# A change to a kernel

A Trainium2 kernel in raw Bass. Each change is traced through the code before it is run; then its result is given, and at the end why.

## The inputs

From the reference program:

~~~python
D_MODEL = 1024
BATCH = 1
SEQ = 512
DEPTH = 2
HEAD_DIM = 64
SWA_HEADS = 6
SWA_KV_HEADS = 2
SWA_GROUP = SWA_HEADS // SWA_KV_HEADS
WINDOW = 128
POOL_WINDOWS = (2, 4, 8, 16)
POOL_GROUP_DIM = 64
POOL_DIM = POOL_GROUP_DIM * len(POOL_WINDOWS)
MLA_HEADS = 6
Q_LORA = 256
KV_LORA = 128
QK_NOPE = 64
QK_ROPE = 32
V_HEAD = 64
QK_HEAD = QK_NOPE + QK_ROPE
ROPE_THETA = 10000.0
Q_BLOCK = 128
N_BUCKETS = 32
MAX_DISTANCE = 128
SWA_Q_DIM = SWA_HEADS * HEAD_DIM
SWA_KV_DIM = SWA_KV_HEADS * HEAD_DIM
MLA_OUT_DIM = MLA_HEADS * V_HEAD
IN_SPLITS = (SWA_Q_DIM, SWA_KV_DIM, SWA_KV_DIM, POOL_DIM, Q_LORA, KV_LORA, QK_ROPE)
IN_DIM = sum(IN_SPLITS)
MIX_DIM = SWA_Q_DIM + POOL_DIM + MLA_OUT_DIM
D_FF = -(-8 * D_MODEL // (3 * 256)) * 256
EPS = 1e-6
CHUNK = 64
MEM_LEN = 256
N_MIXERS = 2
N_A = (DEPTH + 1) // 2
N_B = DEPTH // 2
D_LRU = D_MODEL // 2
LRU_BLOCKS = 8
LRU_BLK = D_LRU // LRU_BLOCKS
CONV_WIDTH = 4
LRU_C = 8.0
FOX_HEADS = 8
FOX_HD = 64
XA_HEADS = 4
XA_HD = 128
def setup_inputs(seed=0):
    out = dict(first_inputs(seed))
    for name, value in second_inputs(seed + 1).items():
        if name != "x":
            out[name + "_2"] = value
    return out
def setup_inputs(seed=0):
    import zlib
    import numpy as np
    out = dict(_drawn_inputs(seed))
    spreads = {}
    factors = {'attn_norm': 3.745,
     'swa_q_gain': 8.0,
     'swa_k_gain': 8.0,
     'swa_sinks': 64.0,
     'pool_scale': 4.257,
     'mla_q_a_gain': 8.0,
     'mla_kv_a_gain': 8.0,
     'mla_q_nope_gain': 8.0,
     'mla_q_rope_gain': 8.0,
     'mla_k_nope_gain': 8.0,
     'mla_k_rope_gain': 8.0,
     'ffn_norm': 2.681,
     'norm_mix_2': 2.982,
     'norm_mem_2': 8.0,
     'xa_q_gain_2': 8.0,
     'xa_k_gain_2': 8.0,
     'b_rgate_2': 26.231,
     'b_igate_2': 27.16,
     'fox_q_gain_2': 22.379,
     'fox_k_gain_2': 24.426,
     'norm_mlp_2': 3.879,
     'conv_b_2': 3.029}
    for name, (base, spread) in spreads.items():
        noise = np.random.default_rng([zlib.crc32(name.encode()), seed]).standard_normal(out[name].shape)
        drawn = base * np.exp(spread * noise) if base else spread * noise
        out[name] = __import__('jax').numpy.asarray(drawn.astype(out[name].dtype))
    for name, factor in factors.items():
        out[name] = (out[name] * factor).astype(out[name].dtype)
    return out
~~~

## The kernel

This version passes the check below. Parts that the changes do not touch are left out, as marked.

~~~python
from contextlib import ExitStack
import numpy as np
import concourse.bass as bass
from concourse import mybir
F32 = mybir.dt.float32
F32R = mybir.dt.float32r
I32 = mybir.dt.int32
ALU = mybir.AluOpType
ACT = mybir.ActivationFunctionType
AX_X = mybir.AxisListType.X
P = 128
D = 1024
T = 512
KT = D // P
TB = T // P
M_MEM = 256
# ... lines 17 to 26 left out
XA_SCALE = 128 ** -0.5
# ... lines 28 to 31 left out
BLOCKS = 16
# ... lines 33 to 36 left out
def _columns():
    at = 0
# ... lines 39 to 71 left out
C_IDENT, C_ONES, C_MASKT, C_MASKQ, C_GATHER, C_SPREAD = 0, 128, 256, 384, 512, 768
N_SPREAD = 10
# ... lines 74 to 77 left out
class Count:
    def __init__(self, sem, kept):
        self.sem, self.n, self.i, self.per = sem, 0, None, 0
        kept.append(self)
    def at(self, k=0):
        if self.i is None or self.per == 0:
            return self.n + k
        return self.i * self.per + (self.n - self.per + k)
    def up(self, k=1):
        self.n += k
        return self.at()
class Emptying:
    def __init__(self, count, u):
        self.sem, self.count, self.u = count.sem, count, u
    def up(self):
        return self.count.at(self.u + 1)
# ... lines 94 to 101 left out
    def emptied(self, b, u=0):
        return self.f[b].at(u + 1)
    def empties(self, b, u=0):
        return Emptying(self.f[b], u)
    def close(self, uses):
        for b, n in uses.items():
            self.r[b].n += n
            self.f[b].n += n
def repeat(eng, kept, times, body, once=()):
    before = [c.n for c in kept]
# ... lines 112 to 120 left out
        assert all(c.n - s == k for c, s, k in zip(kept, start, per))
    for c, s, k in zip(kept, start, per):
        c.n, c.i, c.per = s + k * (times - 1), None, 0
USES_IN_A = {0: 6, 1: 6, 2: 6, 3: 6, 4: 1, 5: 1, 6: 2, 7: 2}
# ... lines 125 to 130 stand in the diff
    def __init__(self, kind, name, heads, per_unit, rows, scale, tile0, place, kidx):
        self.kind, self.name, self.heads, self.per_unit = kind, name, heads, per_unit
        self.rows, self.scale, self.tile0, self.place, self.kidx = rows, scale, tile0, place, kidx
        self.units = heads // per_unit
# ... lines 135 to 153 left out
    def tile(self, h):
        return self.tile0 + (h if self.name == "xa" else h // 2)
# ... lines 156 to 171 left out
XA = Mixer("full", "xa", 4, 1, 128, XA_SCALE, 4, 1, 0)
def build(nc, a):
    with ExitStack() as ctx:
        def sem(name):
            return ctx.enter_context(nc.semaphore(name))
        X_AT, H_AT, A_AT = 0, 16384, 49152
        RAW_AT, HL_AT, P_AT = 139264, 155648, 188416
# ... lines 179 to 188 left out
        wh = [view(f"wh{s}", HL_AT + s * 16384, [BLOCKS, P], F32R) for s in range(2)]
        wl = [view(f"wl{s}", HL_AT + s * 16384 + 8192, [BLOCKS, P], F32R) for s in range(2)]
# ... lines 191 to 202 left out
        nt = keep("nt", [3, T])
# ... lines 204 to 250 left out
        M_AT, O_AT = A_AT, A_AT + 32768
# ... lines 252 to 268 left out
        up = view("up", O_AT + 40960, [2, T])
# ... lines 270 to 273 left out
        memh = view("memh", M_AT + 16384, [KT, 2, M_MEM], F32R)
        ru = view("ru", O_AT, [4, T])
        rg = view("rg", O_AT + 8192, [4, T])
        rxq = view("rxq", O_AT + 16384, [4, T])
        rxk = view("rxk", O_AT + 24576, [4, M_MEM])
        rxv = view("rxv", O_AT + 28672, [2, T])
        uc = view("uc", O_AT + 32768, [4, T])
        ra = view("ra", O_AT + 40960, [4, T])
        rth = view("rth", O_AT + 49152, [4, T])
        uch = view("uch", O_AT + 40960, [4, 2, T], F32R)
# ... lines 284 to 302 left out
        ps = [ctx.enter_context(nc.psum_tensor(f"ps{b}", [P, T], F32)) for b in range(8)]
# ... lines 304 to 310 left out
        free = [sem(f"free{b}") for b in range(8)]
        ld_x = [sem(f"ld_x{i}") for i in range(KT // 2)]
# ... lines 313 to 328 left out
        mem_ready = sem("mem_ready")
        sq_ready, sq_used = sem("sq_ready"), sem("sq_used")
        lat_ready = sem("lat_ready")
        pool_ready = sem("pool_ready")
# ... lines 333 to 338 stand in the diff
        mixed_ready = sem("mixed_ready")
        fz_ready, fl_ready, fc_ready = sem("fz_ready"), sem("fl_ready"), sem("fc_ready")
        uc_ready, gelu_ready, gates_ready = sem("uc_ready"), sem("gelu_ready"), sem("gates_ready")
        one_plus, sqrt_ready = sem("one_plus"), sem("sqrt_ready")
        layers = ["A", "A", "R", "F"]
        def norm_after(l, place):
            if place == "mixer":
                return f"ffn{l}" if layers[l] == "A" else f"mlp{l - 2}"
            if l + 1 == len(layers):
                return None
            return f"attn{l + 1}" if layers[l + 1] == "A" else f"mix{l + 1 - 2}"
# ... lines 350 to 365 left out
        def _(sp):
# ... lines 367 to 371 left out
            def weights(arr, n, nblk, first=0):
                nonlocal g
                slot0 = g % 2
                def one(c, s):
                    if split.n >= 2:
                        sp.wait_ge(w_ready, split.at(-1))
# ... lines 378 to 392 left out
            def side_loads(l, kind):
                if l:
                    sp.wait_ge(h_ready, rows.at())
# ... lines 396 to 471 left out
            sp.wait_ge(st_out, 16 * KT)
        @block.gpsimd
        def _(pool):
# ... lines 475 to 480 left out
            def split(s, nblk, first=False, slot_done=None, early=False):
                full[s].n += 16
                pool.wait_ge(raw_full[s], full[s].at())
                if slot_done is not None:
                    pool.wait_ge(ready[slot_done], bk.filled(slot_done, -1))
                elif not first:
                    pool.wait_ge(w_used, used.at())
# ... lines 488 to 505 left out
                else:
                    high(0)
                    high(1)
                    pool.wait_ge(hi_done, hi.at(-1))
                    low(0).then_inc(hi_done, 1)
                    low(1).then_inc(hi_done, 1)
                    pool.wait_ge(hi_done, hi.at())
# ... lines 513 to 517 left out
            mixo = Count(mix_out, kept)
            mixs = Count(mixed_ready, kept)
# ... lines 520 to 522 left out
            def split_all(n, nblk, slot_done=None):
# ... lines 524 to 536 left out
                pool.wait_ge(w_ready, split_out.at())
            def tt(out, in0, in1, op):
                pool.tensor_tensor(out, in0, in1, op).then_inc(hi_done, 1)
                pool.wait_ge(hi_done, hi.up())
            def tsc(out, in0, scale=1.0):
                pool.tensor_scalar(out, in0, scale, 1.0, ALU.mult, ALU.mult).then_inc(hi_done, 1)
                pool.wait_ge(hi_done, hi.up())
            def windows(l):
# ... lines 545 to 550 left out
                for j in range(2):
                    u_j, t0, t1 = up[:, j, :], win[:, 0, :], win[:, 1, :]
# ... lines 553 to 565 left out
            def mixed(rows, k, src=None):
                if src is None:
                    src = sq[rows, mixo.n % 2, :]
                    pool.wait_ge(mix_out, mixo.up())
                tsc(act[rows, k, 0, :], src)
                pool.tensor_tensor(act[rows, k, 1, :], src, act[rows, k, 0, :].bitcast(F32),
                                   ALU.subtract).then_inc(mixed_ready, 1)
                pool.wait_ge(mixed_ready, mixs.up())
            def prep(m, u):
                pool.wait_ge(hi_ready, qkh.up())
                s, sk = m.slot(u), m.kslot(u)
                n = m.nkeys()
                tt(ql[s][:, :], t[:, 0, :], qh[s][:, :].bitcast(F32), ALU.subtract)
                for r, (k_hi, k_lo) in key_parts(m, u):
                    tt(k_lo[r, 0:n], t[r, 1, 0:n], k_hi[r, 0:n].bitcast(F32), ALU.subtract)
                pool.sem_inc(qk_ready, 1)
# ... lines 582 to 588 left out
            def attention(m, nxt=None, chunk_at=None, recurrence=False, second_at=None, slot_done=None):
                prep(m, 1)
                for hd in range(m.heads + 2):
                    if m.starts(hd):
                        prep(m, m.starts(hd))
                    if m.name == "xa":
                        if hd >= 2:
                            mixed(m.vrow(hd - 2), m.tile(hd - 2))
# ... lines 597 to 602 left out
                    if m.name == "mla" and hd == m.heads:
                        for j in range(2):
                            mixed(slice(0, P), 3 + j, up[:, j, :])
                    if hd >= 2 and m.name != "xa":
                        mixed(m.vrow(hd - 2), m.tile(hd - 2))
# ... lines 608 to 614 stand in the diff
                n_in, nblk = segs[s]
                n_out = segs[s + 1][0]
                split_all(n_in, nblk)
                if kind == "A":
                    bk.close(USES_IN_A)
                    prep(SWA, 0)
# ... lines 621 to 623 left out
                elif kind == "R":
                    bk.close(USES_IN_R)
                    prep(XA, 0)
# ... lines 627 to 649 left out
        def _(pe):
# ... lines 651 to 658 left out
            ucr = Count(uc_ready, kept)
# ... lines 660 to 668 left out
            def passes(out, w_hi, w_lo, v_hi, v_lo, start, stop):
                nonlocal fresh
                first = pe.matmul(out, w_hi, v_hi, start=start, stop=False)
                if fresh:
                    first.then_inc(w_used, 1)
                    fresh = False
                pe.matmul(out, w_hi, v_lo, start=False, stop=False)
                return pe.matmul(out, w_lo, v_hi, start=False, stop=stop)
            def chunk():
                nonlocal g, fresh
                if g == 0:
                    pe.wait_ge(half_ready, wr.up())
                else:
                    pe.wait_ge(w_ready, wr.up())
                g += 1
                fresh = True
                return (g - 1) % 2
            def tile(b, s, blk, n, v, wait=None, start=True, stop=True, off=0):
                for k in range(n):
                    if wait is not None:
                        pe.wait_ge(wait.sem, wait.up())
                    hi, lo = v(k + off, 0), v(k + off, 1)
                    last = passes(ps[b][:, 0:hi.shape[-1]], wh[s][:, blk + k, :], wl[s][:, blk + k, :],
                                  hi, lo, start and k == 0, stop and k == n - 1)
                return last
            def lead_pair(b0, b1, s):
                for j, b in enumerate((b0, b1)):
                    if j and g == 1:
                        pe.wait_ge(w_ready, wr.at())
# ... lines 698 to 704 left out
                for j, b in enumerate((b0, b1)):
                    last = passes(ps[b][:, :], wh[s][:, 8 * j + k, :], wl[s][:, 8 * j + k, :], h[:, k, 0, :], h[:, k, 1, :],
                                  False, True)
                    last.then_inc(ready[b], 1)
            def token_major(b, s, src, tb, width, col=0):
                per = width // P
                cols = slice(tb * P, (tb + 1) * P)
                nonlocal fresh
                for k in range(KT):
                    w_hi = wh[s][:, k * per:(k + 1) * per, :].rearrange("p b n -> p (b n)")
                    w_lo = wl[s][:, k * per:(k + 1) * per, :].rearrange("p b n -> p (b n)")
                    last = passes(ps[b][:, col:col + width], src[:, k, 0, cols], src[:, k, 1, cols],
                                  w_hi, w_lo, k == 0, k == KT - 1)
                return last
            def h_rows(k, half):
                return h[:, k, half, :]
            def norm_sums(tokens):
                pe.wait_ge(free[7], bk.emptied(7, -1))
                pe.matmul(ps[7][:, :], ones[:, :], ssq[:, :], start=True, stop=True).then_inc(ready[7], 1)
                if tokens:
                    pe.wait_ge(free[6], bk.emptied(6, -1))
                    for b in range(TB):
                        last = pe.matmul(ps[6][:, b:b + 1], ssq[:, b * P:(b + 1) * P], ones[:, 0:1],
                                         start=True, stop=True)
                    last.then_inc(ready[6], 1)
            def gathered(kind, idx, rows, b, n, start, stop, width=T):
                pe.wait_ge(sq_ready, sqr.up())
                w0 = 32 - 2 * idx
                w = width // TB
                for q in range(TB):
                    last = pe.matmul(ps[b][32 * q:32 * q + 32, 0:w], gather[rows, kind, w0:w0 + 32],
                                     sq[rows, n % 2, q * w:(q + 1) * w], start=start, stop=stop)
                last.then_inc(ready[b] if stop else sq_used, 1)
            def done(last, tt):
                last.then_inc(ready[tt % 4], 1)
            def claim(tt):
                pe.wait_ge(free[tt % 4], bk.emptied(tt % 4, tt // 4 - 1))
                return tt % 4
# ... lines 743 to 751 left out
            def in_a(first):
# ... lines 753 to 774 left out
                for b in range(TB):
                    last = token_major(b0, s, h, b, P, col=b * P)
# ... lines 777 to 786 left out
                for b in range(TB):
                    cols = slice(b * P, (b + 1) * P)
                    bb = claim(11 + b)
                    done(passes(ps[bb][:, 0:384], ckvn[:, 0, cols], ckvn[:, 1, cols], w_hi, w_lo, True, True), 11 + b)
                for i in range(3):
                    bb = claim(15 + i)
# ... lines 793 to 814 left out
            def mem_in(t0, n0, gu, then=None):
                pe.wait_ge(mem_ready, mr.up(KT))
                pe.wait_ge(free[7], bk.emptied(7))
                pe.matmul(ps[7][:, 0:M_MEM], ones[:, :], ssq[:, 0:M_MEM], start=True, stop=True).then_inc(ready[7], 1)
                pe.wait_ge(free[6], bk.emptied(6))
                for b in range(2):
                    last = pe.matmul(ps[6][:, b:b + 1], ssq[:, b * P:(b + 1) * P], ones[:, 0:1],
                                     start=True, stop=True)
                last.then_inc(ready[6], 1)
                for c in range(2):
                    if c and then:
                        then()
                    s = chunk()
                    for j in range(2):
                        tt = t0 + 2 * c + j
                        done(tile(claim(tt), s, 8 * j, KT, lambda k, half: memh[:, k, half, :]), tt)
                pe.wait_ge(free[5], bk.emptied(5, gu - 1))
            def mem_values(t0):
                for c in range(2):
                    s = chunk()
                    for mb in range(2):
                        tt = t0 + 2 * c + mb
                        done(token_major(claim(tt), s, memh, mb, 256), tt)
# ... lines 838 to 867 stand in the diff
                norm_sums(True)
                for tt in range(2, 9):
                    if tt % 2 == 0:
                        s = chunk()
                    done(tile(claim(tt), s, 8 * (tt % 2), KT, h_rows), tt)
                pe.wait_ge(fc_ready, 1)
                pe.wait_ge(free[5], bk.emptied(5, -1))
                for b in range(TB):
                    last = pe.matmul(ps[5][:, b * 16:(b + 1) * 16], fc[0:16, b * P:(b + 1) * P], ident[0:16, 0:16],
                                     start=True, stop=True)
                last.then_inc(ready[5], 1)
# ... lines 879 to 902 left out
            def prep(m, u):
                spread_to(6, u, u, m.place)
                if m.name == "swa":
                    if u == 0:
                        spread_to(7, 0, 3, m.place)
                elif m.name == "mla":
                    spread_to(7, 1 + u, 6 + u // 2, m.place)
                elif m.name == "fox":
                    spread_to(7, u, 4 + u, m.place)
                else:
                    spread_to(7, u, u, 1, M_MEM, slice(64, P))
            def start(m):
                pe.wait_ge(rs_ready, rsr.up(2 if m.name == "xa" else 1))
                if m.name == "mla":
                    spread_to(7, 0, 9, m.place)
                prep(m, 0)
            def attention(m, vcols, keys, heads=None, nxt=None, s_pool=None):
                def score_rows(hd, half):
# ... lines 921 to 924 left out
                    for i in (0, 1) if half == 0 else (2, 3):
# ... lines 926 to 938 left out
                        if m.kind == "band":
# ... lines 940 to 942 left out
                            last = pe.matmul(ps[b][:, c0 + lo:c0 + 256], anti_r[:, :], biasq[:, heads[hd], lo:256],
                                             start=False, stop=True)
                        else:
                            last = pe.matmul(ps[b][:, c0:c0 + 256], qi, k[:, 0:256], start=True, stop=True)
                        if i % 2:
                            last.then_inc(ready[b], 1)
                def score_columns(hd):
# ... lines 950 to 956 left out
                    for j in range(keys):
# ... lines 958 to 974 left out
                        last = pe.matmul(out, neg_ones_r[:, :], maxima, start=False, stop=m.kind == "full")
                        if m.kind == "causal":
                            last = pe.matmul(ps[b][:, 0:P], ident_r[:, :], maskt_r[:, :], start=False, stop=True)
# ... lines 978 to 980 left out
                        if m.kind != "band" or j % 2:
                            last.then_inc(ready[b], 1)
# ... lines 983 to 986 left out
                def weighted(hd):
                    pt = pts[m.name][hd % 2]
                    pe.wait_ge(free[4], bk.emptied(4, hd - 1))
                    if m.kind == "causal":
# ... lines 991 to 995 left out
                        last.then_inc(ready[4], 1)
                    elif m.kind == "band":
# ... lines 998 to 1004 left out
                        last.then_inc(ready[4], 1)
                    else:
# ... lines 1007 to 1010 left out
                        last.then_inc(ready[4], 1)
# ... lines 1012 to 1038 left out
            def out_proj(waits):
# ... lines 1040 to 1042 left out
                for c in range(N_OUT):
                    s = chunk()
                    for j in range(2):
                        pe.wait_ge(free[j], bk.emptied(j, -1))
                        for k in range(KT - 1 if c == 0 else KT):
                            if c == 0 and j == 0 and waits[k]:
                                pe.wait_ge(mixed_ready, mixr.up(waits[k]))
# ... lines 1050 to 1052 left out
                    if c == 0:
                        pe.wait_ge(mixed_ready, mixr.up(waits[KT - 1]))
                        for j in range(2):
                            block(s, j, KT - 1).then_inc(ready[j], 1)
# ... lines 1057 to 1059 left out
            def up_body(first):
                def body(i):
                    for s2 in range(2):
# ... lines 1063 to 1069 left out
                        for j in range(2):
                            b = 2 * s2 + j
                            pe.wait_ge(free[b], bk.emptied(b, -1))
                            tile(b, s, 8 * j, KT, h_rows).then_inc(ready[b], 1)
                    bk.close({0: 1, 1: 1, 2: 1, 3: 1})
                return body
            def down_body(chunks, blocks):
                def body(i):
                    for b in range(2):
# ... lines 1079 to 1083 left out
                        last.then_inc(ready[b], 1)
# ... lines 1085 to 1112 left out
        def _(sc):
# ... lines 1114 to 1125 left out
            def fn(out, in_, f, **kw):
                return sc.activation(out, in_, f, **kw)
            def exp_set():
                sc.preload_act_table_set("natural_log_exp_and_others")
            def stat(b, u, rows, n, scale):
                if sdone.n:
                    sc.wait_ge(stat_done, sdone.at())
                sdone.n += 1
                sc.wait_ge(ready[b], bk.filled(b, u))
                fn(nt[rows, 0, 0:n], ps[b][rows, 0:n], ACT.Ln, scale=scale, bias=col("eps")[rows]).then_inc(act_step, 1)
                sc.wait_ge(act_step, step.up())
                fn(nt[rows, 1, 0:n], nt[rows, 0, 0:n], ACT.Exp, scale=-0.5).then_inc(act_step, 1)
                sc.wait_ge(act_step, step.up())
                fn(nt[rows, 2, 0:n], nt[rows, 1, 0:n], ACT.Square).then_inc(stat_y, 1)
            def prep(m, u, after=None):
                sc.wait_ge(norm_qk, nqk.up())
                if after is not None:
                    sc.wait_ge(ready[3], bk.filled(3, (2 * after + 1) if m.kind == "causal" else after))
                n = m.nkeys()
                last = fn(qh[m.slot(u)][:, :], t[:, 0, :], ACT.Copy)
                for r, (k_hi, k_lo) in key_parts(m, u):
                    last = fn(k_hi[r, 0:n], t[r, 1, 0:n], ACT.Copy)
                last.then_inc(hi_ready, 1)
            def square_rows(k, b, gains):
                sc.wait_ge(free[b], bk.emptied(b))
                sc.wait_ge(h_ready, hr.at(-1))
                fn(h[:, k, 0, :], x[:, k, :], ACT.Copy, scale=col(gains, k)).then_inc(h_hi_ready, 1)
                fn(sq[:, b, :], x[:, k, :], ACT.Square).then_inc(square_ready, 1)
                hr.n += 1
            sc.wait_ge(ld_vec, 16)
            for k in range(KT):
                sc.wait_ge(ld_x[k // 2], 16)
                if k >= 2:
                    sc.wait_ge(h_ready, hr.at(-1))
                fn(h[:, k, 0, :], x[:, k, :], ACT.Copy, scale=col("attn0", k)).then_inc(h_hi_ready, 1)
                fn(sq[:, k % 2, :], x[:, k, :], ACT.Square).then_inc(square_ready, 1)
# ... lines 1162 to 1167 left out
            last = fn(spread[:, :, :].rearrange("p a n -> p (a n)"), cst[:, C_SPREAD:C_SPREAD + N_SPREAD * P], ACT.Copy)
            last.then_inc(consts_ready, 1)
            sc.wait_ge(turns_ready, 1)
            fn(rev[:, :], ang[:, :], ACT.Sin).then_inc(sines_ready, 1)
            exp_set()
            bk.close({4: 1, 5: 1})
            def squares(order):
# ... lines 1175 to 1191 left out
                def square(n, rows, src, width=T):
                    wait_for(n)
                    fn(sq[rows, n % 2, 0:width], src, ACT.Square).then_inc(sq_ready, 1)
                return square
            full = slice(0, P)
            def in_a():
                square = squares(["u", (7, 1), (6, 1), "u", "u", "u", "u", (4, 0)] + ["u"] * 8 + [(5, 0)])
# ... lines 1199 to 1217 left out
                for i in range(3):
# ... lines 1219 to 1221 left out
                    fn(kraw[:, i, :], ps[tt % 4][:, :], ACT.Copy).then_inc(free[tt % 4], 1)
                for i in range(MLA_HEADS):
# ... lines 1224 to 1227 left out
                    square(11 + i, slice(0, 96), ps[tt % 4][0:96, :])
                stat(5, 0, full, P, 1.0)
                bk.close(USES_IN_A)
            def mem_squares(j):
                sc.wait_ge(ld_mem, 16 * mem_loads[0])
                for k in range(KT):
                    if k >= 2:
                        sc.wait_ge(mem_ready, mr.at(-1))
                    fn(sq[:, k % 2, 0:M_MEM], memx[:, k, :], ACT.Square).then_inc(square_ready, 1)
                    fn(memh[:, k, 0, :], memx[:, k, :], ACT.Copy, scale=col(f"mem{j}", k)).then_inc(h_hi_ready, 1)
# ... lines 1238 to 1278 stand in the diff
                stat(7, 0, full, T, 1.0 / D)
                stat(6, 0, full, TB, 1.0 / D)
                sc.wait_ge(fz_ready, 1)
                fn(fa[0:16, :], fz[0:16, :], ACT.Abs).then_inc(act_step, 1)
                sc.wait_ge(act_step, step.up())
                fn(fe[0:16, :], fa[0:16, :], ACT.Exp, scale=-1.0).then_inc(act_step, 1)
                sc.wait_ge(act_step, step.up())
                fn(fa[0:16, :], fe[0:16, :], ACT.Ln, bias=col("one")[0:16]).then_inc(fl_ready, 1)
                mem_squares(1)
                sc.wait_ge(mem_ready, mr.at())
# ... lines 1289 to 1307 left out
            def attention(m, l, nxt=None):
                def exponentials(hd):
# ... lines 1310 to 1323 left out
                    if m.name == "swa":
# ... lines 1325 to 1327 left out
                        fn(es[s, :], ps[5][s, :], ACT.Exp, bias=col(f"sink{l}", sink)[s]).then_inc(free[5], 1)
                def reciprocal(hd):
# ... lines 1330 to 1337 left out
                    fn(rt[v, :], src, ACT.Ln).then_inc(act_step, 1)
                    sc.wait_ge(act_step, step.up())
                    fn(rt[v, :], rt[v, :], ACT.Exp, scale=-1.0).then_inc(recip_ready, 1)
# ... lines 1341 to 1369 left out
            def rounded(k, src):
                sc.wait_ge(prod_ready, prod.up())
                dst = act[:, k, 0, :] if isinstance(k, int) else act[:, bass.ds(k, 1), 0, :].rearrange("p a t -> p (a t)")
                fn(dst, src, ACT.Copy).then_inc(act_hi_ready, 1)
            def silu_body(i):
                for s in range(2):
                    sc.wait_ge(free[2 * s], bk.emptied(2 * s))
                    fn(t[:, 2 + s, :], t[:, s, :], ACT.Silu).then_inc(silu_ready, 1)
# ... lines 1378 to 1388 left out
            for l, kind in enumerate(layers):
                if kind == "A":
# ... lines 1391 to 1393 left out
                    if l == 0:
                        sc.wait_ge(lam_in, 1)
                        fn(sm[:, 20:24], sm[:, 16:20], ACT.Exp, scale=-1.0).then_inc(lam_out, 1)
# ... lines 1397 to 1421 left out
        def _(dve):
# ... lines 1423 to 1439 left out
            den = Count(den_ready, kept)
            rec = Count(recip_ready, kept)
            mixo = Count(mix_out, kept)
# ... lines 1443 to 1448 stand in the diff
                dve.tensor_tensor(out, in0, in1, op).then_inc(sig.sem, 1)
                dve.wait_ge(sig.sem, sig.up())
            def tsc(out, in0, s1, s2=None, op0=ALU.mult, op1=ALU.bypass, sig=chain):
# ... lines 1452 to 1459 left out
            def inverse_root(b, u, rows, n, scale):
# ... lines 1461 to 1470 left out
            def stat(b, u, rows, n, scale, out):
                v = inverse_root(b, u, rows, n, scale)
                tt(out, v, nt[rows, 1, 0:n], ALU.mult, sdone)
                dve.sem_inc(free[b], 1)
            def head_stat(b, u, n, place, row=0):
                w = n // TB
                v = inverse_root(b, u, full, w, 1.0)
                tt(v, v, nt[:, 1, 0:w], ALU.mult, sdone)
                hi_rows, lo_rows = slice(row, row + 32), slice(row + 32, row + 64)
                for q in range(TB):
                    cols = slice(q * w, (q + 1) * w)
                    tsc(rs[place][hi_rows, cols], ps[b][32 * q:32 * q + 32, 0:w], 1.0)
                for q in range(TB):
                    cols = slice(q * w, (q + 1) * w)
                    tt(rs[place][lo_rows, cols], ps[b][32 * q:32 * q + 32, 0:w], rs[place][hi_rows, cols].bitcast(F32),
                       ALU.subtract, chain if q < TB - 1 else rsr)
                dve.sem_inc(free[b], 1)
# ... lines 1488 to 1554 left out
            def evac(b, u, dst, rows=full, width=T):
                dve.wait_ge(ready[b], bk.filled(b, u))
                tt(dst, ps[b][rows, 0:width], rstd[rows, 0:width], ALU.mult, bk.empties(b, u))
            def in_a(l):
# ... lines 1559 to 1592 left out
                evac(2, 2, up[:, 1, :])
                dve.sem_inc(up_ready, 1)
                head_stat(4, 0, T, 0)
                bk.close(EARLY_IN)
# ... lines 1597 to 1600 left out
                for i in range(MLA_HEADS):
                    b, u = (18 + i) % 4, (18 + i) // 4
                    dve.wait_ge(ready[b], bk.filled(b, u))
                    dve.wait_ge(sq_ready, s0 + 12 + i)
# ... lines 1605 to 1613 stand in the diff
                dve.wait_ge(ready[7], bk.filled(7, 1 + j))
                tsc(up[:, j, :], ps[7][:, :], col(f"pools{l}", j), sig=bk.empties(7, 1 + j))
            def mem_row(j, k):
                c = f"mem{j}"
                dve.wait_ge(square_ready, sqd.up())
                tt(ssq[:, 0:M_MEM], ssq[:, 0:M_MEM], sq[:, k % 2, 0:M_MEM], ALU.add)
                dve.wait_ge(h_hi_ready, hhi.up())
                stt(memh[:, k, 1, :], memx[:, k, :], col(c, k), memh[:, k, 0, :].bitcast(F32),
                    ALU.mult, ALU.subtract, mr)
# ... lines 1623 to 1630 stand in the diff
            def mem_values(t0, xv, i):
                b, u = (t0 + i) % 4, (t0 + i) // 4
                dve.wait_ge(ready[b], bk.filled(b, u))
                c, mb = i // 2, i % 2
                tsc(xv[:, mb, c * 256:(c + 1) * 256], ps[b][:, 0:256], rtokm[:, mb:mb + 1], sig=bk.empties(b, u))
            def in_r(j):
                stat(7, 0, full, T, 1.0 / D, rstd[:, :])
# ... lines 1638 to 1654 stand in the diff
                    mem_values(24, rxv, i)
# ... lines 1656 to 1670 stand in the diff
                    w = col("convw", 4 * (3 - back) + i)
                    stt(uc[:, i, back:T], ru[:, i, 0:T - back], w, uc[:, i, back:T], ALU.mult, ALU.add)
                split(uc[:, i, :], uch[:, i, 0, :], uch[:, i, 1, :], ucr)
            def in_f(j):
                dve.memset(vof[:, :, :].rearrange("p b n -> p (b n)"), 1.0).then_inc(dve_step, 1)
                dve.wait_ge(dve_step, chain.up())
                stat(7, 0, full, T, 1.0 / D, rstd[:, :])
                stat(6, 0, full, TB, 1.0 / D, rtok)
                r = slice(0, 16)
                evac(0, 0, fz[r, :], r)
# ... lines 1681 to 1692 left out
                dve.memset(ssq[:, 0:M_MEM], 0.0).then_inc(dve_step, 1)
                dve.wait_ge(dve_step, chain.up())
                for i in range(8):
                    dst = fq[:, i, :] if i < 4 else fk[:, i - 4, :]
# ... lines 1697 to 1700 left out
                for c in range(2):
                    for b in range(TB):
                        n = 9 + 4 * c + b
                        dve.wait_ge(ready[n % 4], bk.filled(n % 4, n // 4))
                        dst = vof[:, b, c * 384:(c + 1) * 384].rearrange("p (h a c) -> p h a c", h=2, a=3)[:, :, 0::2, :]
# ... lines 1706 to 1720 left out
            def prep(m, l, u):
                dve.wait_ge(ready[6], bk.filled(6, u))
                if nqk.n:
                    dve.wait_ge(qk_ready, nqk.at())
# ... lines 1725 to 1744 left out
                else:
                    dve.wait_ge(ready[7], bk.filled(7, u))
                    xk, n = rxk if layers[l] == "R" else fxk, M_MEM
# ... lines 1748 to 1757 left out
            def start(m, l):
                if m.name in ("swa", "fox"):
                    halves(key_pairs[m.name][0])
                if m.name == "mla":
                    dve.wait_ge(ready[7], bk.filled(7, 0))
                    r = slice(64, P)
                    tt(ts[r, :], krp[r, :], ps[7][r, :], ALU.mult, bk.empties(7, 0))
                    for s in range(2):
                        split(ts[r, :], key[s][r, 0, :], key[s][r, 1, :], chain)
                prep(m, l, 0)
            def attention(m, l, nxt=None):
# ... lines 1769 to 1790 left out
                def out(hd):
                    v, s = m.vrow(hd), m.srow(hd)
                    dve.wait_ge(ready[4], bk.filled(4, hd))
                    if m.name == "swa":
# ... lines 1795 to 1801 stand in the diff
                    if m.name == "xa":
                        dve.sem_inc(free[5], 1)
                maxima(0, 0)
                prep(m, l, 1)
                maxima(0, 1)
                if m.name == "swa":
                    head_stat(5, -1, T, 1)
                for hd in range(m.heads + 2):
                    if hd + 1 < m.heads:
                        maxima(hd + 1, 0)
                    if m.starts(hd):
                        prep(m, l, m.starts(hd))
                    if m.name == "mla" and hd == m.heads:
                        mixs.n += 2
# ... lines 1816 to 1819 left out
                        if nxt:
                            start(nxt, l)
                    if hd + 1 < m.heads:
                        maxima(hd + 1, 1)
# ... lines 1824 to 1830 stand in the diff
                    dve.memset(ssq[:, :], 0.0).then_inc(dve_step, 1)
                    dve.wait_ge(dve_step, chain.up())
                for k in range(KT):
                    b = k % 2
# ... lines 1835 to 1892 left out
def constants():
# ... lines 1894 to 1904 left out
    for group in (0, 32, 64, 96):
        for i in range(N_SPREAD):
            at = C_SPREAD + i * P
# ... lines 1908 to 1911 left out
        for at in (e, 384 + 383 - e):
# ... lines 1913 to 1924 left out
def blocks(w):
    k, n = w.shape
    return w.reshape(k // P, P, n // P, P).transpose(1, 2, 0, 3).reshape(P, -1, P)
# ... lines 1928 to 1930 left out
def chunks(parts, per=BLOCKS):
    b = np.concatenate(parts, axis=1)
    pad = -b.shape[1] % per
    b = np.concatenate([b, np.zeros((P, pad, P), b.dtype)], axis=1)
    return b.reshape(P, -1, per * P).transpose(1, 0, 2)
# ... lines 1936 to 1983 left out
def in_a_weights(v, l):
    w = v["w_in"][l]
    zeros = np.zeros((D, 64), w.dtype)
# ... lines 1987 to 1997 left out
def mem_weights(w):
    return [blocks(w[:, 0:512]), wide(w[:, 512:768]), wide(w[:, 768:1024])]
def kernel(**inputs):
# ... lines 2001 to 2007 left out
    w_f = v["w_in_b_2"][0]
    forget = np.concatenate([np.repeat(w_f[:, 1536:1544], 2, axis=1), np.zeros((D, P - 16), w_f.dtype)], 1)
    gate, up = v["w_gate"], v["w_up"]
# ... lines 2011 to 2014 left out
    arrays = {
# ... lines 2016 to 2021 left out
        "invc": pool_counts(),
        "mem": v["mem_2"][0].T,
        "w_in_a": np.stack([in_a_weights(v, l) for l in range(2)]),
# ... lines 2025 to 2033 stand in the diff
        "w_out_b": np.stack([chunks([blocks(v["w_out_2"][l])]) for l in range(2)]),
        "w_up": np.stack([np.stack([chunks([blocks(w1[l][:, s * half:(s + 1) * half])]) for s in range(2)])
                          for l in range(2)]),
        "w_down_b": np.stack([np.stack([chunks([blocks(w2[l][s * half:(s + 1) * half])]) for s in range(2)])
# ... lines 2038 to 2049 left out
~~~

## The check

Each version is built for the chip and then run in the instruction-level simulator with its race detector on. The run must end, and the outputs must be finite and agree with the reference within bounds. A version can fail by a data race, a semaphore race, a deadlock, NaN or inf, wrong values, a read of memory that it has not written, or a refusal by the build. The simulator fills memory that was never written with NaN and refuses most reads of bytes that still belong to an earlier tile. The race detector takes semaphore waits and drains, with what follows from them, as order. Queue order serves between TensorE's matmuls and transposes, except in the row-tile case below; on another engine it does not order a compute instruction's write after an earlier compute instruction's read, whatever the distance. It also counts as data races, when nothing orders them, two engines on one PSUM bank and 32-partition quadrant, reads included; two matmuls from different row tiles of one tiling mode into one bank and quadrant; and two Pool instructions in which different Q7 cores both read or both write the same 16 partitions, the cores being counted from each operand's start partition. A wait on an engine's compute instruction covers its earlier compute instructions. Most reads of SBUF or PSUM bytes last written under another tensor's name are refused, padding included.

## Change 1, to the kernel above

~~~diff
--- before.py
+++ after.py
@@ -125,6 +125,7 @@
 USES_IN_R = {0: 7, 1: 7, 2: 7, 3: 7, 4: 1, 5: 1, 6: 2, 7: 2}
 USES_IN_F = {0: 8, 1: 7, 2: 7, 3: 7, 4: 2, 5: 2, 6: 2, 7: 2}
 EARLY_IN = {6: 2, 7: 2}
+GATE_TILE, QUERY_TILE = 12, 20
 def late(uses):
     return {b: n for b, n in uses.items() if b < 6}
 class Mixer:
@@ -333,6 +334,7 @@
         silu_ready, act_ready = sem("silu_ready"), sem("act_ready")
         norm_qk, hi_ready, qk_ready = sem("norm_qk"), sem("hi_ready"), sem("qk_ready")
         max_ready, dg_ready, mix_out = sem("max_ready"), sem("dg_ready"), sem("mix_out")
+        rec_ready = sem("rec_ready")
         sum_ready = sem("sum_ready")
         up_ready = sem("up_ready")
         den_ready, recip_ready = sem("den_ready"), sem("recip_ready")
@@ -608,7 +610,8 @@
                     if hd == m.heads and nxt:
                         prep(nxt, 0)
                     if recurrence and hd < 4:
-                        mixed(slice(0, P), hd)
+                        pool.wait_ge(rec_ready, hd + 1)
+                        mixed(slice(0, P), hd, rg[:, hd, :])
                 bk.close(m.uses())
             s = 0
             for l, kind in enumerate(layers):
@@ -838,30 +841,45 @@
             def mem_gathers(n0):
                 for i in range(4):
                     gathered(2, i, slice(0, P), 5, n0 + i, i == 0, i == 3, M_MEM)
+            def gates():
+                s = chunk()
+                for j in range(4):
+                    pe.wait_ge(uc_ready, ucr.up())
+                    for gate in range(2):
+                        tt = GATE_TILE + 2 * j + gate
+                        bb = claim(tt)
+                        done(passes(ps[bb][:, :], wh[s][:, 4 * gate + j, :], wl[s][:, 4 * gate + j, :],
+                                    uch[:, j, 0, :], uch[:, j, 1, :], True, True), tt)
             def in_r():
                 lead_pair(claim(0), claim(1), chunk())
                 norm_sums(True)
-                for c in range(1, 6):
+                for c in range(1, 4):
                     s = chunk()
                     for j in range(2):
                         tt = 2 * c + j
                         done(tile(claim(tt), s, 8 * j, KT, h_rows), tt)
+                mem_in(8, 0, 0)
+                gates()
+                mem_gathers(0)
                 pe.wait_ge(free[4], bk.emptied(4, -1))
-                for i in range(4):
-                    gathered(2, i, slice(0, P), 4, i, i == 0, i == 3)
-                mem_in(12, 4, 0)
-                mem_gathers(4)
-                s = chunk()
-                for j in range(4):
-                    pe.wait_ge(uc_ready, ucr.up())
-                    for gate in range(2):
-                        tt = 16 + 2 * j + gate
-                        bb = claim(tt)
-                        done(passes(ps[bb][:, :], wh[s][:, 4 * gate + j, :], wl[s][:, 4 * gate + j, :],
-                                    uch[:, j, 0, :], uch[:, j, 1, :], True, True), tt)
-                bk.close(EARLY_IN)
-                start(XA)
-                mem_values(24)
+                for c in range(2):
+                    s = chunk()
+                    for j in range(2):
+                        i = 2 * c + j
+                        done(tile(claim(QUERY_TILE + i), s, 8 * j, KT, h_rows), QUERY_TILE + i)
+                        if c:
+                            gathered(2, j, slice(0, P), 4, 4 + j, j == 0, False)
+                for c in range(2):
+                    s = chunk()
+                    for mb in range(2):
+                        tt = 24 + 2 * c + mb
+                        done(token_major(claim(tt), s, memh, mb, 256), tt)
+                        if tt == 24:
+                            for i in (2, 3):
+                                gathered(2, i, slice(0, P), 4, 4 + i, False, i == 3)
+                        if tt == 26:
+                            bk.close(EARLY_IN)
+                            start(XA)
                 bk.close(late(USES_IN_R))
             def in_f():
                 lead_pair(claim(0), claim(1), chunk())
@@ -1238,41 +1256,45 @@
                     mr.n += 1
             mem_loads = [0]
             def in_r():
-                square = squares(["u", "u", "u", (4, 0), "u", "u", "u", (5, 0)])
+                square = squares(["u", "u", "u", (5, 0), "u", "u", "u", (4, 0)])
                 stat(7, 0, full, T, 1.0 / D)
                 stat(6, 0, full, TB, 1.0 / D)
                 mem_squares(0)
                 sc.wait_ge(mem_ready, mr.at())
+                stat(7, 1, full, M_MEM, 1.0 / D)
+                stat(6, 1, full, 2, 1.0 / D)
+                for i in range(4):
+                    sc.wait_ge(free[i], bk.emptied(i, 1))
+                    fn(rg[:, i, :], rg[:, i, :], ACT.Gelu_apprx_tanh).then_inc(gelu_ready, 1)
                 for i in range(4):
                     sc.wait_ge(free[i], bk.emptied(i, 2))
-                    square(i, full, rxq[:, i, :])
-                stat(7, 1, full, M_MEM, 1.0 / D)
-                stat(6, 1, full, 2, 1.0 / D)
-                stat(4, 0, full, P, 1.0)
-                for i in range(4):
-                    sc.wait_ge(free[i], bk.emptied(i, 3))
-                    square(4 + i, full, rxk[:, i, :], M_MEM)
-                stat(5, 0, full, M_MEM // TB, 1.0)
-                for i in range(4):
-                    fn(rg[:, i, :], rg[:, i, :], ACT.Gelu_apprx_tanh).then_inc(gelu_ready, 1)
+                    square(i, full, rxk[:, i, :], M_MEM)
                 for j in range(4):
                     for gate, bias, dst in ((1, "ib", ru), (0, "rb", ra)):
-                        tt = 16 + 2 * j + gate
+                        tt = GATE_TILE + 2 * j + gate
                         sc.wait_ge(ready[tt % 4], bk.filled(tt % 4, tt // 4))
                         fn(dst[:, j, :], ps[tt % 4][:, :], ACT.Sigmoid, bias=col(bias, j)).then_inc(free[tt % 4], 1)
-                sc.wait_ge(free[2], bk.emptied(2, 5))
+                last = GATE_TILE + 6
+                sc.wait_ge(free[last % 4], bk.emptied(last % 4, last // 4))
                 for j in range(4):
                     fn(rth[:, j, :], ra[:, j, :], ACT.Tanh, scale=csp[:, j:j + 1]).then_inc(act_step, 1)
                     step.up()
                 sc.wait_ge(act_step, step.at())
+                exp_set()
                 for j in range(4):
                     fn(ra[:, j, :], ra[:, j, :], ACT.Exp, scale=csn[:, j:j + 1]).then_inc(act_step, 1)
                     step.up()
                 sc.wait_ge(act_step, step.at())
-                prep(XA, 0)
+                stat(5, 0, full, M_MEM // TB, 1.0)
                 for j in range(4):
                     fn(rth[:, j, :], rth[:, j, :], ACT.Sqrt).then_inc(sqrt_ready, 1)
                 exp_set()
+                for i in range(4):
+                    b, u = (QUERY_TILE + i) % 4, (QUERY_TILE + i) // 4
+                    sc.wait_ge(free[b], bk.emptied(b, u))
+                    square(4 + i, full, rxq[:, i, :])
+                stat(4, 0, full, P, 1.0)
+                prep(XA, 0)
                 bk.close(USES_IN_R)
             def in_f():
                 square = squares(["u"] * 7 + [(4, 0)] + ["u"] * 3 + [(4, 1)] + ["u"] * 3 + [(5, 1)])
@@ -1443,6 +1465,7 @@
             mixs = Count(mixed_ready, kept)
             ucr = Count(uc_ready, kept)
             gel = Count(gelu_ready, kept)
+            recd = Count(rec_ready, kept)
             sqrtr = Count(sqrt_ready, kept)
             full = slice(0, P)
             def tt(out, in0, in1, op, sig=chain):
@@ -1605,9 +1628,9 @@
                     tt(qc[:, i, :], ps[b][:, :], cgq[:, :], ALU.mult, bk.empties(b, u))
                 sqr.n += 17
                 bk.close(late(USES_IN_A))
-            def mixed_out():
+            def mixed_out(back=1):
                 if mixo.n >= 2:
-                    dve.wait_ge(mixed_ready, mixs.at(-1))
+                    dve.wait_ge(mixed_ready, mixs.at(-back))
                 mixs.n += 1
                 return sq[:, mixo.n % 2, :]
             def pooled(l, j):
@@ -1623,8 +1646,8 @@
             def mem_out(scale):
                 stat(7, 1, full, M_MEM, 1.0 / D, scale[:, 0:M_MEM])
                 stat(6, 1, full, 2, 1.0 / D, rtokm)
-            def mem_keys(t0, xk, scale):
-                for i in range(4):
+            def mem_keys(t0, xk, scale, n=4, first=0):
+                for i in range(first, first + n):
                     b, u = (t0 + i) % 4, (t0 + i) // 4
                     dve.wait_ge(ready[b], bk.filled(b, u))
                     tt(xk[:, i, :], ps[b][:, 0:M_MEM], scale[:, 0:M_MEM], ALU.mult, bk.empties(b, u))
@@ -1638,17 +1661,21 @@
                 stat(6, 0, full, TB, 1.0 / D, rtok)
                 dve.memset(ssq[:, 0:M_MEM], 0.0).then_inc(dve_step, 1)
                 dve.wait_ge(dve_step, chain.up())
-                for i in range(12):
-                    dst = (ru, rg, rxq)[i // 4]
-                    evac(i % 4, i // 4, dst[:, i % 4, :])
-                    if i < KT:
-                        mem_row(j, i)
-                    if i >= 5 and i % 2:
-                        conv((i - 5) // 2)
+                for i in range(KT):
+                    evac(i % 4, i // 4, (ru, rg)[i // 4][:, i % 4, :])
+                    mem_row(j, i)
+                    if i in (3, 5, 7):
+                        conv((i - 3) // 2)
                 mem_out(t[:, 1, :])
+                mem_keys(8, rxk, t[:, 1, :], 2)
+                conv(3)
+                mem_keys(8, rxk, t[:, 1, :], 2, 2)
+                head_stat(5, 0, M_MEM, 1, 64)
+                for i in range(4):
+                    evac((QUERY_TILE + i) % 4, (QUERY_TILE + i) // 4, rxq[:, i, :])
+                    if i:
+                        recurrence(i - 1)
                 head_stat(4, 0, T, 1)
-                mem_keys(12, rxk, t[:, 1, :])
-                head_stat(5, 0, M_MEM, 1, 64)
                 bk.close(EARLY_IN)
                 start(XA, 2)
                 for i in range(4):
@@ -1656,15 +1683,14 @@
                 bk.close(late(USES_IN_R))
             def recurrence(i):
                 dve.wait_ge(sqrt_ready, sqrtr.up())
-                w, hs = nt[:, 0, :], nt[:, 1, :]
+                w, hs = t[:, 2, :], uc[:, i, :]
                 stt(w, ra[:, i, :], 1.0, rth[:, i, :], ALU.add, ALU.mult)
                 tt(w, w, ru[:, i, :], ALU.mult)
                 tt(w, w, uc[:, i, :], ALU.mult)
                 dve.tensor_tensor_scan(hs, ra[:, i, :], w, 0.0, ALU.mult, ALU.add).then_inc(dve_step, 1)
                 dve.wait_ge(dve_step, chain.up())
                 dve.wait_ge(gelu_ready, gel.up())
-                dst = mixed_out()
-                tt(dst, hs, rg[:, i, :], ALU.mult, mixo)
+                tt(rg[:, i, :], hs, rg[:, i, :], ALU.mult, recd)
             def conv(i):
                 tsc(uc[:, i, :], ru[:, i, :], col("convw", 12 + i), col("convb", i), ALU.mult, ALU.add)
                 for back in (1, 2, 3):
@@ -1795,7 +1821,7 @@
                         dve.wait_ge(free[5], bk.emptied(5, hd))
                         tt(es[s, :], ps[4][s, :], es[s, :], ALU.add, den)
                     dve.wait_ge(recip_ready, rec.up())
-                    dst = mixed_out()
+                    dst = mixed_out((3 if hd < 3 else 2) if m.name == "xa" and layers[l] == "R" else 1)
                     tt(dst[v, :], ps[4][v, :], rt[v, :], ALU.mult, bk.empties(4, hd))
                     dve.sem_inc(mix_out, 1)
                     mixo.up()
@@ -1824,7 +1850,9 @@
                     if m.name == "swa" and hd < 2:
                         pooled(l, hd)
                     if m.name == "xa" and layers[l] == "R" and hd < 4:
-                        recurrence(hd)
+                        mixs.n += 1
+                        if hd == 1:
+                            recurrence(3)
                 bk.close(m.late())
             def resid(gains):
                 if gains:
@@ -2025,9 +2053,10 @@
         "w_out_a": np.stack([chunks([blocks(w_out[l])]) for l in range(2)]),
         "w_gu": np.stack([chunks([blocks(gate_up[l])]) for l in range(2)]),
         "w_down_a": np.stack([chunks([blocks(v["w_down"][l])], DOWN_A) for l in range(2)]),
-        "w_in_r": chunks([blocks(v["w_in_a_2"][0])] + mem_weights(v["w_mem_kv_2"][0])[:1]
+        "w_in_r": chunks([blocks(v["w_in_a_2"][0][:, 0:D])] + mem_weights(v["w_mem_kv_2"][0])[:1]
                          + [pairs_of_blocks(v["w_rgate_2"][0]), pairs_of_blocks(v["w_igate_2"][0]),
-                            np.zeros((P, 8, P), w_f.dtype)] + mem_weights(v["w_mem_kv_2"][0])[1:]),
+                            np.zeros((P, 8, P), w_f.dtype), blocks(v["w_in_a_2"][0][:, D:])]
+                         + mem_weights(v["w_mem_kv_2"][0])[1:]),
         "w_in_f": chunks([blocks(forget), blocks(w_f[:, 0:1024]), np.zeros((P, 8, P), w_f.dtype),
                           wide(w_f[:, 1024:1280]), wide(w_f[:, 1280:1536]), blocks(w_f[:, 1544:2056])]
                          + mem_weights(v["w_mem_kv_2"][1])),
~~~

### Trace

1. The diff in order.
 - Constants: GATE_TILE = 12, QUERY_TILE = 20.
 - New semaphore `rec_ready`.
 - Pool attention: the recurrence product now comes from `rg[:, hd, :]` after `rec_ready`, not from `sq`.
 - PE `in_r`: new `gates()`. Order is tiles 0..7, `mem_in(8, 0, 0)`, gates (12..19), `mem_gathers(0)` on bank 5, queries (20..23) with gathers on bank 4, values (24..27), and `start(XA)` before the last value tile.
 - ACT `in_r`: new `squares` order, gelu moved up, rxk squares before the sigmoids, rxq squares at the end.
 - DVE: `recd`, `mixed_out(back)`, `mem_keys(n, first)`, reordered `in_r`, recurrence using `t[:, 2, :]`, `uc` and `rg`, three recurrences moved into `in_r`, and the `back` of 3 or 2.
 - Host: `w_in_r` blocks reordered.

2. Weights against chunks. Blocks of `w_in_a_2[:, 0:D]`: 8 columns of 8 = 64 = 4 chunks. Key blocks: 32 = 2 chunks. Gates: 4 + 4 + 8 zeros = 1 chunk. `[:, D:]`, the query columns: 32 = 2 chunks. Values: 2 chunks. The total is 11, as before (6 + 2 + 1 + 2). PE takes 1 + 3 + 2 + 1 + 2 + 2 = 11. This closes.

3. Bank uses. Tiles 0..27 give 7 uses each on banks 0..3. Bank 4 has one use, bank 5 one, and banks 6 and 7 two each. `USES_IN_R` is `{0: 7, 1: 7, 2: 7, 3: 7, 4: 1, 5: 1, 6: 2, 7: 2}`. This closes.

4. Stat order. ACT runs 7/0, 6/0, 7/1, 6/1, 5/0, 4/0. DVE runs stat 7, stat 6, `mem_out` (7/1, 6/1), `head_stat(5, 0, ...)`, `head_stat(4, 0, ...)`. The orders agree, so the one-at-a-time `stat_done` handshake matches.

5. Does a gate output clobber `uch`? `uch` covers O_AT+40960..57344 and `ra` covers O_AT+40960..49152. `ra[:, 0]` lies on `uch[:, 0, 0]`. ACT takes gate 1 first (tile 13), then gate 0 (tile 12), each after `ready`, so both matmul groups on `uch[:, 0]` have ended. `ra[:, 2]` and `ra[:, 3]` lie on `uch[:, 1]`, read by tiles 14 and 15, finished by then. `rth` lies on `uch[:, 2:4]` and is written after all sigmoids. `last` = 18 gives bank 2, use 4, the final gate-0 tile. `ru[:, j]` is overwritten only after `conv(j)`, through `uc_ready` and the matmul. This closes.

6. Convolution order on DVE: i = 3, 5, 7 give `conv(0)`, `conv(1)`, `conv(2)`, and `conv(3)` follows two key evacuations. All `ru` rows are evacuated by i = 3. PE's `uc_ready` wait for j = 0 needs only `conv(0)`. PE tile 12 claims bank 0 at `emptied(0, 2)`, tile 8's evacuation, which is the first of `mem_keys(8, rxk, t[:, 1, :], 2)`. Nothing holds back here.

7. Squares order. The list is "u", "u", "u", (5, 0), "u", "u", "u", (4, 0). PE gathers 0..3 on bank 5 increment `sq_used` three times, then `ready[5]`. Gathers 4, 5, 6 use `stop` False and increment `sq_used`, and gather 7 has `i == 3` and increments `ready[4]`. The list matches. `sq` has two slots, chosen by `n % 2`, so square 2 rewrites the slot gather 0 reads. `square` calls `wait_for(n)` before writing. Its body is left out, but the list entries name the consumer of each square, and "u" is the gather's `sq_used`.

8. When does gather 0 run on PE, compared with ACT's square 2? ACT in printed order:
 - `stat(7, 1, ...)`, `stat(6, 1, ...)`;
 - four gelus, after `bk.emptied(i, 1)`, which DVE supplies;
 - `square(0)`, after `emptied(0, 2)`;
 - `square(1)`, after `emptied(1, 2)`;
 - `square(2)`, which needs gather 0's read of slot 0;
 - `square(3)`, which needs gather 1's;
 - only then the sigmoids, which increment `free[tt % 4]` for tiles 12..19.

 PE in printed order: `mem_in(8, 0, 0)` with `then` None, so it issues no gather; `gates()`; then `mem_gathers(0)`. Gather 0 is therefore behind every gate tile.

9. Can `gates()` finish without a sigmoid? `claim(tt)` is `pe.wait_ge(free[tt % 4], bk.emptied(tt % 4, tt // 4 - 1))`, and `emptied` is `self.f[b].at(u + 1)`.
 - j = 0: tiles 12 and 13 claim banks 0 and 1 at use 2, supplied by keys 8 and 9. They pass.
 - j = 1: tiles 14 and 15 claim banks 2 and 3 at use 2, supplied by keys 10 and 11. They pass.
 - j = 2: tile 16 claims bank 0 with `emptied(0, 3)`, four emptyings of `free[0]` in this phase. They are tiles 0, 4 and 8 by DVE and tile 12.
 Tile 12 is emptied only by `fn(dst[:, j, :], ps[tt % 4][:, :], ACT.Sigmoid, ...).then_inc(free[tt % 4], 1)`, at ACT's j = 0, second trip.

10. Could another engine supply that fourth count on `free[0]`? DVE after `mem_keys(8, rxk, t[:, 1, :], 2, 2)` enters `head_stat(5, 0, M_MEM, 1, 64)`. That needs bank 5's gathers and ACT's `stat(5, 0, ...)`, both still ahead. Its next `free[0]` increment is the evacuation of tile 20, later still. Pool never increments `free`. No other source is printed.

11. The cycle: PE stands at `claim(16)` and needs ACT's sigmoid of tile 12. ACT stands at `square(2, ...)` and needs `sq_used` from PE's gather 0. Gather 0 is behind `claim(16)` in PE's program. Matmuls start in program order, as the Trainium skill's page "TensorE: Matmul & The Clock Gate" states, and the sequencer waits stand in one stream too, so gather 0 cannot overtake. The ACT queue is strict FIFO by the same page, so the sigmoids cannot overtake square 2.

12. Did the former order have the same shape? There, `mem_gathers(4)` stood before the gate loop, so all squares were consumed before PE claimed a bank that ACT's sigmoids empty. The swap of `gates()` and `mem_gathers(0)` is what makes the cycle.

13. Remaining places. `recurrence` leaves `hs` in `uc[:, i, :]`, whose last reader is the same engine's preceding product, waited on through `chain`. `rg` is read by DVE after gelu through `gelu_ready`, and by Pool after `rec_ready >= hd + 1`. `recd` rises once per recurrence: three in `in_r`, the fourth at hd = 1. Pool needs 4 only at hd = 3. For `mixed_out`, `sq` slots are reused two outputs later. At hd = 2, Pool's order is recurrence 0, recurrence 1, recurrence 2, output 0, recurrence 3, output 1. These later accesses are not reached.

14. Weighing. The PE/ACT cycle of step 11 uses no timing and occurs on every schedule in layer R. If the unseen `wait_for` held no wait for slot reuse, the result would instead be a race on `sq`, but its per-consumer list speaks for the wait. The run is forecast to stop in a deadlock, with PE at the claim of tile 16 and ACT at its third square.

Verdict before the run: it deadlocks (chance of passing: 3 in 100).

### Result

The version deadlocked.

~~~text
DeadlockException: Deadlock detected!
simulate(): machine quiescent with 18 timeline(s) still parked — deadlock:
  Core 0: PE waits for ACT, ACT waits for PE.
  The program has branches, so an instruction said to be still to come may never run.
  Core 0: PE is stuck at I-6845 (Matmult, kernel.py:674): free0 (Sem114) is 90 and must be >= 91. ACT I-11943 (Activation, kernel.py:1145) would add 1, but comes 5 instructions after I-11936, where ACT is stuck; 67 more instructions would add to it.
  Core 0: ACT is stuck at I-11936 (Activation, kernel.py:1145): sq_used (Sem155) is 26 and must be >= 27. PE I-6865 (Matmult, kernel.py:738) would add 1, but comes 16 instructions after I-6845, where PE is stuck; 18 more instructions w
~~~

## Trying a fix

Step 11 found this cycle. PE I-6845, parked with `free0` at 90 below 91, is `claim(16)`; ACT I-11936, with `sq_used` at 26 below 27, is square 2. Their missing increments are ACT I-11943 and PE I-6865. `mem_gathers(0)` must precede `gates()`. The message is cut.

~~~diff
--- before.py
+++ after.py
@@ -860,6 +860,6 @@
                         done(tile(claim(tt), s, 8 * j, KT, h_rows), tt)
                 mem_in(8, 0, 0)
+                mem_gathers(0)
                 gates()
-                mem_gathers(0)
                 pe.wait_ge(free[4], bk.emptied(4, -1))
                 for c in range(2):
~~~

Gathers 0 to 3 need only the key squares, and those follow DVE's emptying of tiles 8 to 11, so ACT reaches the sigmoids before PE needs tile 16's bank. Chunk, bank and square counts stay as they were. The later query gathers wait on nothing behind them. What remains is risk in parts never reached: the in-place recurrence, `mixed_out(back)` and left-out uses of `t[:, 2, :]`. The printed counts for these close, so a pass is likelier than not. Chance of passing: 82 in 100.

The patched version passed the check.

The run confirms that the cycle is gone and that the reordered rest of layer R passes the check; it was not run on a chip. The patch cures the fault. "`mem_gathers(0)` must precede `gates()`" is too strong: gathers 0 and 1 have to precede tile 16's claim. The patch gives up the overlap of gate tiles 12 to 15 with the key squares. All four gathers after tile 15 would serve too, by the code.

## Why change 1 failed

The deciding rule comes from the code: each engine's waits stand in its own program order, so a wait cannot be met by work that stands, on another engine, behind a wait for something that this engine does only after its own wait. Before the change, `mem_gathers(4)` stood ahead of the gate tiles, so nothing behind a gate claim was owed to ACT's squares. The same semaphore waits would hang a chip (not run).

The trace in hindsight. Steps 8 to 11 decided it and hold. Step 13 is false: it gives Pool's order as "recurrence 0, recurrence 1, recurrence 2, output 0, recurrence 3, output 1". In Pool's loop the `xa` output `mixed(m.vrow(hd - 2), m.tile(hd - 2))` stands before the recurrence branch, so the order is recurrence 0, recurrence 1, output 0, recurrence 2, output 1, recurrence 3. This did not touch the verdict, and the patched version passes with that order. Steps 7 and 8 rested on the left-out `wait_for`; the message's `sq_used` wait on ACT settles that doubt. Step 10's search of printed sources for `free[0]` is supported by the message naming ACT's activation.

To carry over. When a change moves one group of instructions past another on one engine, check whether the group now first waits for something, such as an emptied bank, that another engine supplies only after steps that need the group now behind it, counting the buffer slots and bank uses by hand.
